# A change to a kernel

A Trainium2 kernel in Tile. Each change is traced through the code before it is run; then its result is given, and at the end why.

## The inputs

From the reference program:

~~~python
D_MODEL = 2048
BATCH = 1
SEQ = 256
DEPTH = 1
GRID_W = 64
MIX_W = D_MODEL
RWKV_W = MIX_W // 2
ATTN_W = MIX_W - RWKV_W
HEAD_DIM = 64
RWKV_HEADS = RWKV_W // HEAD_DIM
ATTN_Q_HEADS = ATTN_W // HEAD_DIM
ATTN_KV_HEADS = 4
KV_GROUPS = ATTN_Q_HEADS // ATTN_KV_HEADS
KV_W = ATTN_KV_HEADS * HEAD_DIM
DECAY_LORA = 96
AAA_LORA = 96
GATE_LORA = 256
GN_EPS = 64e-5
ROPE_THETA = 10000.0
ROPE_AXIS_DIM = HEAD_DIM // 2
Q_BLOCK = 128
NORM_EPS = 1e-6
PEER_HEADS = 8
PEER_KEY_DIM = 256
PEER_HALF = PEER_KEY_DIM // 2
N_KEYS = 128
N_EXPERTS = N_KEYS * N_KEYS
PEER_TOPK = 16
PEER_CHUNK = 128
RWKV_SPLITS = (RWKV_W, 2 * RWKV_W, 3 * RWKV_W,
               3 * RWKV_W + DECAY_LORA, 3 * RWKV_W + 2 * DECAY_LORA,
               3 * RWKV_W + 2 * DECAY_LORA + AAA_LORA, 3 * RWKV_W + 2 * DECAY_LORA + 2 * AAA_LORA)
RWKV_COLS = 3 * RWKV_W + 2 * DECAY_LORA + 2 * AAA_LORA + GATE_LORA
IN_SPLITS = (RWKV_COLS, RWKV_COLS + ATTN_W, RWKV_COLS + ATTN_W + KV_W)
def setup_inputs(seed: int = 0) -> dict:
    key = jax.random.key(seed)
    ks = jax.random.split(key, 32)
    L, D, C = DEPTH, D_MODEL, RWKV_W
    nrm = lambda k, shape, scale: jax.random.normal(k, shape, jnp.float32) * scale
    return {
        "x": nrm(ks[0], (BATCH, SEQ, D), 1.0),
        "w_in": nrm(ks[1], (L, D, IN_COLS), D ** -0.5),
        "mu_prev": jax.random.uniform(ks[2], (L, RWKV_COLS), jnp.float32, 0.0, 0.5),
        "mu_next": jax.random.uniform(ks[3], (L, RWKV_COLS), jnp.float32, 0.0, 0.5),
        "w0": jax.random.uniform(ks[4], (L, 2, C), jnp.float32, -6.0, -1.0),
        "w2": nrm(ks[5], (L, 2, DECAY_LORA, C), 0.5 * DECAY_LORA ** -0.5),
        "a0": nrm(ks[6], (L, 2, C), 0.1),
        "a2": nrm(ks[7], (L, 2, AAA_LORA, C), AAA_LORA ** -0.5),
        "g2": nrm(ks[8], (L, GATE_LORA, C), GATE_LORA ** -0.5),
        "k_k": 0.85 + nrm(ks[9], (L, C), 0.05),
        "k_a": 1.0 + nrm(ks[10], (L, C), 0.05),
        "r_k": nrm(ks[11], (L, RWKV_HEADS, HEAD_DIM), 0.1),
        "lnx_w": 1.0 + nrm(ks[12], (L, C), 0.02),
        "lnx_b": nrm(ks[13], (L, C), 0.01),
        "q_norm_w": 1.0 + nrm(ks[14], (L, HEAD_DIM), 0.02),
        "k_norm_w": 1.0 + nrm(ks[15], (L, HEAD_DIM), 0.02),
        "w_out": nrm(ks[16], (L, MIX_W, D), MIX_W ** -0.5),
        "norm1_w": 1.0 + nrm(ks[17], (L, D), 0.02),
        "norm2_w": 1.0 + nrm(ks[18], (L, D), 0.02),
        "w_pq": nrm(ks[19], (L, D, PEER_HEADS * PEER_KEY_DIM), D ** -0.5),
        "sub_keys": nrm(ks[20], (L, PEER_HEADS, 2, N_KEYS, PEER_HALF), PEER_HALF ** -0.5),
        "u_tab": nrm(ks[21], (L, N_EXPERTS, D), D ** -0.5),
        "v_tab": nrm(ks[22], (L, N_EXPERTS, D), 0.1),
        "normf_w": 1.0 + nrm(ks[23], (D,), 0.02),
    }
def setup_inputs(seed=0):
    import zlib
    import numpy as np
    out = dict(_drawn_inputs(seed))
    spreads = {}
    factors = {'w2': 5.91,
     'a0': 3.881,
     'k_k': 13.094,
     'k_a': 2.672,
     'lnx_w': 32.976,
     'lnx_b': 59.427,
     'q_norm_w': 8.0,
     'k_norm_w': 8.0,
     'norm1_w': 3.825,
     'norm2_w': 34.085,
     'normf_w': 8.29}
    for name, (base, spread) in spreads.items():
        noise = np.random.default_rng([zlib.crc32(name.encode()), seed]).standard_normal(out[name].shape)
        drawn = base * np.exp(spread * noise) if base else spread * noise
        out[name] = __import__('jax').numpy.asarray(drawn.astype(out[name].dtype))
    for name, factor in factors.items():
        out[name] = (out[name] * factor).astype(out[name].dtype)
    return out
~~~

## The kernel

This version passes the check below. Parts that the changes do not touch are left out, as marked.

~~~python
import numpy as np
import concourse.bass as bass
import concourse.tile as tile
from concourse import mybir
F = mybir.dt.float32
R = mybir.dt.float32r
BF = mybir.dt.bfloat16
U32 = mybir.dt.uint32
I32 = mybir.dt.int32
AF = mybir.ActivationFunctionType
OP = mybir.AluOpType
AX = mybir.AxisListType
PSUM = bass.MemoryType.PSUM
DRAM = bass.MemoryType.DRAM
PRM = {}
_o = 0
for _n, _w in (("mp", 30), ("mn", 30), ("w0", 16), ("a0", 16), ("kk", 8), ("ka", 8), ("rk", 8),
# ... lines 18 to 21 left out
CST = {}
_o = 0
for _n, _w in (("ident", 128), ("ones", 128), ("bones", 128), ("ml", 64), ("mr", 64),
               ("md", 32), ("h01", 2), ("carry", 256), ("iota", 128)):
    CST[_n] = (_o, _w)
    _o += _w
NCST = _o
RAWB = 4
# ... lines 30 to 35 stand in the diff
    def put(n, v):
        o, w = CST[n]
        c[:, o:o + w] = v.reshape(128, w)
    p = np.arange(128)
    h, l = p // 64, p % 64
    j = np.arange(64)
    put("ident", np.eye(128))
    put("ones", np.ones((128, 128)))
    put("bones", (h[:, None] == h[None]).astype(float))
    put("ml", (l[:, None] < j[None]).astype(float))
    put("mr", (l[:, None] <= j[None]).astype(float))
    put("md", -(l[:, None] % 32 < np.arange(32)[None]).astype(float))
    put("h01", np.stack([l < 32, l >= 32], 1).astype(float))
    put("carry", np.tile((np.arange(256) % 64 != 0).astype(float), (128, 1)))
    rot = np.zeros((128, 128))
    for q in range(128):
        b = q % 32
        if b < 16:
            rot[q + 16, q] = -1.0
        else:
            rot[q - 16, q] = 1.0
    swp = np.zeros((128, 128))
    swp[p, (p + 64) % 128] = 1.0
# ... lines 59 to 65 left out
    return c, np.concatenate([rot, swp, np.cos(ang), np.sin(ang)], 1).astype(np.float32)
def layout(i):
# ... lines 68 to 102 left out
    l2 = np.concatenate([f("w2")[0], f("a2")[0]], 0).reshape(4, 96, 4, 256)
# ... lines 104 to 112 left out
def body(tc, a, out, dbg={}):
    nc = tc.nc
    V, S, G, T = nc.vector, nc.scalar, nc.gpsimd, nc.tensor
    open_pools = []
    def pool(name, bufs=1, space=None, side=None):
        kw = {k: v for k, v in (("space", space), ("side", side)) if v is not None}
        if space is None or space == PSUM:
            kw["reuse_waits"] = "tile"
        c = tc.tile_pool(name=name, bufs=bufs, **kw)
        p = c.__enter__()
        open_pools.append((p, c))
        return p
# ... lines 125 to 131 left out
    def mm(o, l, r, start=True, stop=True):
        T.matmul(o, l, r, start=start, stop=stop, skip_group_check=True)
    def act(o, i, f=AF.Copy, **kw):
        S.activation(o, i, f, **kw)
    def tt(e, o, x, y, op):
        e.tensor_tensor(o, x, y, op=op)
# ... lines 138 to 141 left out
    C = lambda n: cst[:, CST[n][0]:CST[n][0] + CST[n][1]]
    Pm = lambda n, j=0, w=1: prm[:, PRM[n][0] + j:PRM[n][0] + j + w]
    ident, ones, bones = C("ident"), C("ones"), C("bones")
# ... lines 145 to 148 left out
    hw0 = der[:, 30:46]
    V.tensor_scalar(hw0, Pm("w0", 0, 16), 0.5, None, op0=OP.mult)
    ha0 = der[:, 46:62]
    V.tensor_scalar(ha0, Pm("a0", 0, 16), 0.5, None, op0=OP.mult)
    ka1 = der[:, 62:70]
    V.tensor_scalar(ka1, Pm("ka", 0, 8), -1.0, 1.0, op0=OP.mult, op1=OP.add)
# ... lines 155 to 157 left out
    rstdb = const.tile([128, 256], F)
# ... lines 159 to 167 left out
    def rsqrt(pool_, o, x, n, scale, add, guard=None):
        w = pool_.tile([128, 4, n], F, name=f"rs{n}")
        v, y, q, h = (w[:, j] for j in range(4))
        V.tensor_scalar(v, x, scale, add, op0=OP.mult, op1=OP.add)
        V.tensor_scalar(h.bitcast(I32), v.bitcast(I32), 1, None, op0=OP.logical_shift_right)
# ... lines 173 to 184 left out
    ps = pool("ps", 1, PSUM)
    NB = {"pr": 2, "pt": 1, "pc": 3}
    def bank(tag="pr"):
        return ps.tile([128, 512], F, name=tag, bufs=NB[tag])
    def pj(w=256):
        return pp.tile([128, w], F, name="pj")
    two = lambda p: p.rearrange("p (a b) -> p a b", a=2)
    stp = pool("st2")
    todo, raws, hl = [], {}, {}
    at_ = {"load": 0, "split": 0, "use": 0}
    def load_piece():
        i = at_["load"]
        raws[i] = stp.tile([128, 8, 128], F, name="raw", bufs=RAWB)
        todo[i][0](raws[i])
        at_["load"] += 1
    def split_piece():
        i = at_["split"]
        raw = raws.pop(i)
        H = stp.tile([128, 8, 128], R, name="wH", bufs=AHEAD + 1)
        L = stp.tile([128, 8, 128], R, name="wL", bufs=AHEAD + 1)
        act(H, raw)
        tt(todo[i][2], L, raw, H.bitcast(F), OP.subtract)
        hl[i] = (H, L)
        at_["split"] += 1
    def go():
        i = at_["use"]
        while at_["load"] < min(len(todo), i + AHEAD + RAWB):
            if at_["load"] >= at_["split"] + RAWB:
                split_piece()
            load_piece()
        while at_["split"] < min(len(todo), i + AHEAD + 1):
            split_piece()
        todo[i][1](*hl.pop(i))
        at_["use"] += 1
    def from_rows(src):
        return lambda raw: nc.sync.dma_start(raw, src)
    tasks = []
    def step():
        for t in list(tasks):
            if next(t, StopIteration) is StopIteration:
                tasks.remove(t)
    xp, done, zs, sgl_, tl_ = {}, set(), {}, [], []
# ... lines 227 to 240 stand in the diff
        V.scalar_tensor_tensor(zs[:, 1:], z[:, :-1], Pm("mp", n), zs[:, 1:], op0=OP.mult, op1=OP.add)
        V.scalar_tensor_tensor(zs[:, :-1], z[:, 1:], Pm("mn", n), zs[:, :-1], op0=OP.mult, op1=OP.add)
    def ev_lora(n, p):
        if n == 24:
            tl_.append(wk.tile([128, 4, 256], F, name="tl"))
        t = tl_[0][:, n - 24] if n < 28 else sgl[:, n - 28]
        yield from shift(n, p, t)
# ... lines 248 to 253 stand in the diff
    def ev_unit(n, p):
        nm, u, i = "rkv"[n // 8], n % 8 // 2, n % 2
        if i == 0:
            zs[nm, u] = wk.tile([128, 2, 256], F, name="z" + nm, bufs=2)
# ... lines 258 to 271 stand in the diff
                for b in range(2):
                    s = slice(b * 128, (b + 1) * 128)
# ... lines 274 to 280 stand in the diff
    def out_attn(n):
        def use(H, L):
            p = pj()
            for k in range(8):
                mm3(p, H[:, k], L[:, k], yS[0][:, 8 + k, 0], yS[0][:, 8 + k, 1], k == 0, k == 7)
            tasks.append(add_out([(n, p)]))
        return from_rows(a["wout"][n, :, 8:16, :]), use, V
# ... lines 288 to 296 left out
    def out_scan(m):
        def use(H, L):
            o = []
            for i in range(2):
                p = pj()
                for k in range(4):
                    mm3(p, H[:, 4 * i + k], L[:, 4 * i + k], yS[0][:, k, 0], yS[0][:, k, 1], k == 0, k == 3)
                o.append((2 * m + i, p))
            tasks.append(add_out(o))
        return two_rows(m, 0), use, V
    sqs = {}
    def square_sum(n):
        for b in range(2):
            mm(pss[:, b:b + 1], sqs[n][:, b * 128:(b + 1) * 128], ones[:, 0:1], n + b == 3, n == 15)
    def late(m):
        def use(H, L):
            for i in range(2):
                n = 2 * m + i
                p = bank()[:, :256] if n % 2 else pj()
# ... lines 316 to 337 left out
    def query(n, c):
        def use(H, L):
# ... lines 340 to 363 left out
        w = skp.tile([128, 128], F, name="mr", bufs=2)
# ... lines 365 to 367 left out
    def up(i, j, c, eng):
        def use(H, L):
            if c == 0:
                upp[i, j] = bank() if j else pj(512)
# ... lines 372 to 378 left out
        return from_rows(a["u"][2 * i + j, :, c:c + 8, :]), use, eng
    pd = {}
    def down(g, dc, e0, eng):
        last = g == 15 and dc == 3
        def part(b, e0, H, L):
            aH, aL = aHL[g]
            t = slice(b * 128, (b + 1) * 128)
            for e in range(2):
                mm3(pd[0][b], aH[:, e0 + e, t], aL[:, e0 + e, t], H[:, e], L[:, e], e0 + e == 0, e0 + e == 7)
        def use(H, L):
            H, L = (t.rearrange("p (e a) b -> p e (a b)", e=2) for t in (H, L))
            if e0 == 0:
                pd[0] = [bank("pc") for _ in range(2)]
            if last and e0 == 4:
                pd[1] = H, L
                return
            for b in range(2):
                if last and e0 == 6:
                    part(b, 4, *pd[1])
                part(b, e0, H, L)
                if e0 == 6:
                    o = acc[:, b, dc * 512:(dc + 1) * 512]
                    tt(V, o, pd[0][b], o, OP.add)
# ... lines 402 to 414 stand in the diff
    todo += [out_scan(m) for m in range(8)]
    NO = len(todo)
    todo += [late(m) for m in range(8)]
    todo += [query(n, c) for n in range(16) for c in (0, 8)]
    ups = [(i, j, c) for i in range(64) for j in range(2) for c in (0, 8)]
    eng_of = lambda: V if len(todo) % 3 == 0 else G
    for r, (i, j, c) in enumerate(ups[:4 * NSB]):
        todo.append(up(i, j, c, V if 9 <= r < ROUTE + 68 else G))
    for g in range(16):
        for dc in range(4):
            for e0 in range(0, 8, 2):
                todo.append(down(g, dc, e0, eng_of()))
        for x in ups[4 * NSB + 16 * g:4 * NSB + 16 * g + 16]:
            todo.append(up(*x, eng_of()))
# ... lines 429 to 434 left out
    pro = pool("pro", side="right")
    xrs = [pro.tile([128, 4, 256], F, name=f"xr{c}") for c in range(4)]
    def tokens(c):
        for k in range(4):
            n = 4 * c + k
            act(xS[:, n, 0], xrs[c][:, k], AF.Copy, scale=Pm("n1", n))
            V.scalar_tensor_tensor(xS[:, n, 1], xrs[c][:, k], Pm("n1", n), xS[:, n, 0].bitcast(F),
                                   op0=OP.mult, op1=OP.subtract)
    def squares(c):
        sq = pro.tile([128, 4, 256], F, name="xq", bufs=2)
        act(sq, xrs[c], AF.Square)
# ... lines 446 to 460 stand in the diff
    rstd = const.tile([128, 2, 1], F)
# ... lines 462 to 470 stand in the diff
            mm(pss[:, b:b + 1], sms[c][:, b * 128:(b + 1) * 128], ones[:, 0:1], c + b == 0, c == 3)
    rsqrt(const, rstd[:, :, 0], pss, 2, 1.0 / 2048, 1e-6)
    go()
    psb = bank("pt")[:, :256]
    for b in range(2):
        T.transpose(psb[:, b * 128:(b + 1) * 128], rstd.to_broadcast([128, 2, 128])[:, b], ident)
    act(rstdb, psb)
    step()
# ... lines 479 to 486 stand in the diff
        p = bank(bt)[:, :8].rearrange("p (b i h) -> p b i h", b=2, i=2)
        for b in range(2):
            for i in range(2):
                mm(p[:, b, i], sq[:, i, b * 128:(b + 1) * 128], bones[:, 0:128:64], b + i == 0, True)
        rsqrt(pl, s1, p.rearrange("p b i h -> p (b i h)"), 8, scale, add, guard)
    def headspread(s2, s1, bt="pr"):
        p = two(bank(bt))
        for i in range(2):
            for b in range(2):
                T.transpose(p[:, i, b * 128:(b + 1) * 128],
                            s2[:, 4 * b + 2 * i:4 * b + 2 * i + 2].rearrange("p h n -> p (h n)"), ident)
        return p
    def widen(pl, s1, name, bufs=1):
        s2 = pl.tile([128, 8, 64], F, name=name, bufs=bufs)
        act(s2, s1[:, :, None].to_broadcast([128, 8, 64]))
        return s2
    D2 = [dr.tile([4, 128, 4, 8, 64], F, name=f"D{u}") for u in range(4)]
    DV = [dr.tile([4, 128, 4, 64], F, name=f"V{u}") for u in range(4)]
    own = [slice(0, 64), slice(64, 128)]
    oth = own[::-1]
    Ptp = [wk.tile([128, 4, 65], F, name=f"Pt{i}") for i in range(2)]
    for i in range(2):
        V.memset(Ptp[i][:, :, 0:1], 1.0)
    def rev(t, d):
        return t[:, ::-1] if d else t
    c4 = lambda t: t.rearrange("p (c n) -> p c n", n=64)
    bc4 = lambda n, s: C(n)[s, None, :].to_broadcast([C(n)[s].shape[0], 4, C(n).shape[1]])
    ALL = slice(0, 128)
    tri, pcs, kks, ksums, los = {}, {}, {}, {}, {}
    def heads_of(u):
        if u % 2 == 0:
            k = u // 2
            tri[k] = (ldp.tile([128, 32, 32], F, name="L21", bufs=2), ldp.tile([128, 32, 32], F, name="Ld"))
# ... lines 520 to 526 stand in the diff
        yield
# ... lines 528 to 537 stand in the diff
            while not ((9 + 2 * u,) in done and (u < 2 or ("P", u - 2) in done)):
# ... lines 539 to 633 stand in the diff
                V.scalar_tensor_tensor(ksum[:, i], ksum[:, i], rkh[:, 2 * u + i:2 * u + i + 1], zr[:, i],
                                       op0=OP.mult, op1=OP.mult)
            yield
            p = bank()
            mm(p, bones, ksum)
            tt(V, yb[:, 2 * u:2 * u + 2], two(p), zv, OP.mult)
            done.add(("P", u))
    f32 = lambda t: t.rearrange("p a b -> p (a b)")
    inv = {}
    def inverse(k):
        Ld = tri[k][1]
        tt(V, Ld, Ld, C("md")[:, :, None].to_broadcast([128, 32, 32]), OP.mult)
        yield
        Ts = hole(0, [128, 32, 32])
        V.transpose(f32(Ts), f32(Ld))
        yield
        tm = hole(2, [128, 1024])
        for r in range(1, 31):
            o = tm[:, :(31 - r) * r].rearrange("p (t c) -> p t c", c=r)
            tt(V, o, Ts[:, r + 1:, r:r + 1].to_broadcast([128, 31 - r, r]),
               Ts[:, r:r + 1, :r].to_broadcast([128, 31 - r, r]), OP.mult)
# ... lines 655 to 663 left out
    def merge(k):
        L21 = tri[k][0]
        T1, T2 = inv[k]
        for j, u in enumerate((2 * k, 2 * k + 1)):
            TT = hole(2, [128, 16, 64])
            g = slice(16 * j, 16 * j + 16)
            for x in range(2):
                act(TT[:, :, 32 * x:32 * x + 32], T2[:, :, g].rearrange("p t g -> p g t"), AF.Copy,
                    scale=C("h01")[:, x:x + 1])
            p = bank().rearrange("p (g n) -> p g n", n=32)
            for i in range(16):
                for h in range(2):
                    mm(p[64 * h + 32:64 * h + 64, i], L21[64 * h:64 * h + 32, 16 * j + i],
                       T1[64 * h:64 * h + 32, :, 16 * j + i])
            G1 = hole(4, [128, 16, 32])
            for h in range(2):
                s = slice(64 * h + 32, 64 * h + 64)
                act(G1[s], p[s])
            yield
            p = bank().rearrange("p (g n) -> p g n", n=32)
            for i in range(16):
                for h in range(2):
                    s = slice(64 * h + 32, 64 * h + 64)
                    mm(p[64 * h:64 * h + 32, i], G1[s, i], T2[s, :, 16 * j + i])
            for h in range(2):
                s = slice(64 * h, 64 * h + 32)
                act(TT[s, :, 32:64], p[s])
            for ch in range(4):
                nc.sync.dma_start(D2[u][:, :, ch, 7].rearrange("c p n -> p c n"), TT[:, 4 * ch:4 * ch + 4])
            yield
# ... lines 694 to 745 stand in the diff
                yield
            yield from qk_block(g, Pm("qn"))
            done.add(("qk", g))
    pes, pts, sms_, pys = {}, {}, {}, {}
    def scores(e):
        at2 = pools["at2"]
# ... lines 752 to 763 stand in the diff
        pes[e] = at2.tile([128, 2, 256], F, name="pe", bufs=2)
        for b in range(2):
            act(pes[e][:, b], p[:, b], AF.Exp, scale=0.125, bias=mx[:, b:b + 1],
                accum_out=sms_[g][:, b, hq:hq + 1])
    def turned(e):
        p = two(bank())
        pe = pes.pop(e)
        for sb in range(2):
            for b in range(2):
                T.transpose(p[:, sb, b * 128:(b + 1) * 128], pe[:, b, sb * 128:(sb + 1) * 128], ident)
        pts[e] = pools["at2"].tile([128, 2, 256], F, name="pt", bufs=2)
        act(pts[e], p)
    def values(e):
        g, hq = divmod(e, 4)
        if hq == 0:
            pys[g] = bank("pt").rearrange("p (b a n) -> p b a n", a=4, n=64)
# ... lines 780 to 786 stand in the diff
            V.reciprocal(sms_[g], sms_[g])
# ... lines 788 to 794 stand in the diff
            if e > 1:
                values(e - 2)
            if 0 < e < 17:
                turned(e - 1)
            if e < 16:
                while ("qk", g) not in done:
                    yield
                scores(e)
            yield
    def attended():
        for g in range(4):
            while not (g in yA and yS):
                yield
            y = yA[g].rearrange("p b a n -> p b (a n)")
            p = two(bank())
            for j in range(2):
                for b in range(2):
                    T.transpose(p[:, j, b * 128:(b + 1) * 128], y[:, b, j * 128:(j + 1) * 128], ident)
            s = slice(8 + 2 * g, 10 + 2 * g)
            act(yS[0][:, s, 0], p)
            tt(V, yS[0][:, s, 1], p, yS[0][:, s, 0].bitcast(F), OP.subtract)
            yield
        done.add("A")
    QD = nc.scalar
    heads8 = [(j, ch, h) for j in range(2) for ch in range(4) for h in range(2)]
    p8 = lambda: bank("pc").rearrange("p (j c n) -> p j c n", j=2, c=4)
    def chunk_load(us, c):
        PK = [pools["ck"].tile([128, 4, 8, 64], F, name="PK", bufs=4) for _ in us]
        VV = pools["ck"].tile([128, 2, 4, 2, 64], F, name="VV", bufs=2)
        for j, u in enumerate(us):
            QD.dma_start(PK[j], D2[u][c])
            for h in range(2):
                QD.dma_start(VV[oth[h], j, :, h], DV[u][(c + h) % 4, oth[h]])
        return PK, VV
    def chain(k):
        us, Pc = (2 * k, 2 * k + 1), pcs[k]
        rwc = pools["rwc"]
        heads = heads8
        y = ldp.tile([128, 32, 32], F, name="L21", bufs=2)
        y = y.rearrange("p (j i a) b -> p j i (a b)", j=2, i=2).rearrange("p j i (c n) -> p j i c n", n=64)
        N = None
        nxt = chunk_load(us, 0)
        yield
        for c in range(4):
# ... lines 839 to 848 stand in the diff
                mm(pX[own[h], j, ch], PK[j][r, ch, h], VV[r, j, ch, h])
            X = rwc.tile([128, 2, 4, 64], F, name="X")
            act(X, pX)
            yield
            pY = p8()
            if c:
                for j, ch, h in heads:
                    mm(pY[own[h], j, ch], N[own[h], j, ch], PK[j][own[h], ch, 6], j + ch == 0, False)
            pU = p8()
            for j, ch, h in heads:
                mm(pU[own[h], j, ch], PK[j][own[h], ch, 7], X[own[h], j, ch])
            act(VV[own[0], :, :, 0], pU[own[0]], AF.Copy, scale=-1.0)
            V.tensor_scalar(VV[own[1], :, :, 1], pU[own[1]], -1.0, None, op0=OP.mult)
            yield
            if c < 3:
                pN = p8()
                for j, ch, h in heads:
                    mm(pN[own[h], j, ch], PK[j][:, ch, 4 + h], VV[:, j, ch, h])
                N2 = rwc.tile([128, 2, 4, 64], F, name="N", bufs=2)
                pcb = Pc[:, :, :, c:c + 1].to_broadcast([128, 2, 4, 64])
                if c:
# ... lines 870 to 875 stand in the diff
            if c < 2:
                act(yf, pY[:, :, 0:2])
                act(yw, pY[:, :, 2:4])
            else:
                tt(V, yf, pY[:, :, 0:2], yf, OP.add)
                tt(V, yw, pY[:, :, 2:4], yw, OP.add)
# ... lines 882 to 888 stand in the diff
        done.add(("C", k))
    def epilogue(u, y):
        rwc = pools["rwc"]
        j_ = u % 2
        g2 = rwc.tile([128, 2, 256], F, name=f"g2{j_}")
        nc.sync.dma_start(g2, a["g2"][u])
        p = bank("pc")
        mm(p, bones, y)
        V.scalar_tensor_tensor(y, two(p), -1.0 / 64, y, op0=OP.mult, op1=OP.add)
        q = rwc.tile([128, 2, 256], F, name="N", bufs=2)
        act(q, y, AF.Square)
        yield
        s1 = rwc.tile([128, 8], F, name=f"s1{j_}")
        headsum(rwc, q, s1, 1.0 / 64, 64e-5, bt="pc")
        s2 = widen(rwc, s1, "N", 2)
        yield
        tt(V, y, y, headspread(s2, s1, bt="pc"), OP.mult)
        for i in range(2):
            j = 2 * u + i
            act(y[:, i], y[:, i], AF.Identity, scale=Pm("lw", j), bias=Pm("lb", j))
        p = bank("pc")
        for i in range(2):
            for k in range(2):
                mm(p[:, i * 256:(i + 1) * 256], g2[:, k, i * 128:(i + 1) * 128], sgl[:, k], k == 0, k == 1)
# ... lines 913 to 918 stand in the diff
        act(yS[0][:, s, 0], y)
        tt(V, yS[0][:, s, 1], y, yS[0][:, s, 0].bitcast(F), OP.subtract)
    def chains():
        for k in range(2):
            while not (("M", k) in done and "ck" in pools):
                yield
            yield from chain(k)
    x2T = []
    x2 = lambda n: x2T[n // 4][:, n % 4]
    yS = []
    def reorder():
# ... lines 930 to 936 stand in the diff
            yield
# ... lines 938 to 944 stand in the diff
        if i == NX and not yS:
            yS.append(actp.tile([128, 16, 2, 256], R, name="xy"))
        if NX <= i < NA:
            ok = "A" in done and bool(x2T)
# ... lines 949 to 956 stand in the diff
    close(pools["ck"], pools["rwc"], pools["at2"], at, ldp, yB)
    close(yp)
    accp = pool("accp", side="right")
    hhp = pool("hhp", side="right")
    hh = hhp.tile([128, 16, 2, 256], R, name="hh")
    tk = pool("tk", side="right")
    skp = pool("skp", side="right")
    s2p = pool("s2p", side="right")
    pss = bank("pc")
# ... lines 966 to 968 left out
    for m in range(8):
        go()
# ... lines 971 to 974 left out
    rb2 = const.tile([128, 256], F, name="rstdb")
# ... lines 976 to 978 left out
    def sums(h, b):
        v, w = val[:, b, 2 * h], val[:, b, 2 * h + 1]
        cd = cds[h, b] = tk.tile([128, 80], F, name="cd", bufs=3)
        act(cd[:, 0:16], w, AF.Identity, bias=v[:, 0:1])
        for i in range(1, 8):
            act(cd[:, 8 + 8 * i:16 + 8 * i], w[:, 0:8], AF.Identity, bias=v[:, i:i + 1])
        act(cd[:, 72:80], v[:, 8:16], AF.Identity, bias=w[:, 0:1])
    def second():
        for h, b in list(cds):
            w = tk.tile([128, 80], F, name="mr2", bufs=2)
# ... lines 989 to 1018 left out
    SX.append(actp.tile([128, 16, 2, 256], F, name="xy"))
    def turn(b, c):
# ... lines 1021 to 1030 left out
        V.tensor_reduce(gs, gt, axis=AX.X, op=OP.add)
# ... lines 1032 to 1036 left out
        V.tensor_scalar(row, bx, 3, None, op0=OP.logical_shift_right)
        V.tensor_scalar(col, bx, 7, None, op0=OP.bitwise_and)
        mx, i0, g8 = (tk.tile([128, 128], F, name=n) for n in ("mx", "i0", "g8"))
        act(mx, bx, AF.Relu, bias=shift[:, 0:1])
        act(i0, row, AF.Relu, bias=shift[:, 1:2])
        act(g8, row, AF.Abs, bias=shift[:, 1:2])
        act(g8, g8, AF.Relu, bias=shift[:, 2:3], scale=-8.0)
# ... lines 1044 to 1104 left out
    for _ in parts:
# ... lines 1106 to 1160 left out
        act(fo, fo, AF.Copy, scale=rf)
# ... lines 1162 to 1217 left out
    for g in range(16):
        nxt = ready(g + 1) if g < 15 else iter(())
# ... lines 1220 to 1227 left out
        for _ in nxt:
# ... lines 1229 to 1231 left out
        if g == 10:
            for c in range(4):
                nfb.append(sp[0].tile([128, 512], F, name="S"))
# ... lines 1235 to 1250 left out
~~~

## The check

Each version is built for the chip and then run in the instruction-level simulator with its race detector on. The run must end, and the outputs must be finite and agree with the reference within bounds. A version can fail by a data race, a semaphore race, a deadlock, NaN or inf, wrong values, a read of memory that it has not written, or a refusal by the build. The simulator fills memory that was never written with NaN and refuses most reads of bytes that still belong to an earlier tile. Tile gives a tile its slot at its first write; tiles of one tag take their slots in the order in which the code first writes them, while other ready work may be reordered; a deadlock over slots is found when the kernel is built.

## Change 1, to the kernel above

~~~diff
--- before.py
+++ after.py
@@ -30,6 +30,7 @@
 NSB = 26
 AHEAD = 3
 ROUTE = 21
+IRATE = (3, 4)
 EXPC = float(np.exp(-0.5))
 def constants():
     c = np.zeros((128, NCST), np.float32)
@@ -227,14 +228,14 @@
     def x_block(n, c, evict):
         def use(H, L):
             if c == 0:
-                xp[n] = pj()
+                xp[n] = bank()[:, :256] if n == 24 else pj()
             for k in range(8):
                 mm3(xp[n], H[:, k], L[:, k], xS[:, c + k, 0], xS[:, c + k, 1], c + k == 0, c + k == 15)
             if c:
                 tasks.append(evict(n, xp.pop(n)))
         return from_rows(a["win"][n, :, c:c + 8, :]), use, V
     def shift(n, p, zs):
-        z = wk.tile([128, 256], F, name="z", bufs=2)
+        z = pools.get("at2", wk).tile([128, 256], F, name="z", bufs=2)
         tt(V, z, p, rstdb, OP.mult)
         act(zs, z, AF.Identity, scale=c0[:, n:n + 1])
         yield
@@ -248,6 +249,8 @@
         yield
         if n < 26:
             act(t, t, AF.Tanh)
+        if n == 27:
+            done.add("tl")
         elif n > 27:
             act(t, t, AF.Tanh, scale=0.5)
             G.tensor_scalar(t, t, 0.5, 0.5, op0=OP.mult, op1=OP.add)
@@ -258,14 +261,18 @@
         yield from shift(n, p, zs[nm, u][:, i])
         done.add((n,))
     def ev_attn(n, p):
-        tt(V, zA[:, (n - 30) // 2, n % 2], p, rstdb, OP.mult)
+        g = (n - 30) // 2
+        if g not in zA:
+            zA[g] = (at if g in (0, 4) else pools["at2"]).tile([128, 2, 256], F, name=f"zA{g}")
+        tt(V, zA[g][:, n % 2], p, rstdb, OP.mult)
         done.add((n,))
         yield
-    pv2 = []
+    pv2, vA, zA, pools = [], [], {}, {}
     def v_piece(c):
         def use(H, L):
             if c == 0:
                 pv2.extend(pj() for _ in range(2))
+                vA.append(at.tile([128, 2, 256], F, name="vA"))
             H, L = (t.rearrange("p (a b) n -> p a (b n)", b=2) for t in (H, L))
             for k in range(4):
                 kk_ = 4 * c + k
@@ -274,7 +281,7 @@
                     mm3(pv2[b], xS[:, kk_, 0, s], xS[:, kk_, 1, s], H[:, k], L[:, k], kk_ == 0, kk_ == 15)
             if c == 3:
                 for b in range(2):
-                    act(vA[:, b], pv2[b], AF.Identity, scale=rstd[:, b])
+                    act(vA[0][:, b], pv2[b], AF.Identity, scale=rstd[:, b])
                 done.add("V")
         return (lambda raw: nc.sync.dma_start(raw.rearrange("p (a b) n -> p a (b n)", b=2),
                                               a["wv"][:, 4 * c:4 * c + 4, :])), use, V
@@ -402,13 +409,15 @@
                     if g == 15:
                         finish(b, dc, o)
         return from_rows(a["v"][g, dc, :, e0:e0 + 2].rearrange("p e (a b) -> p (e a) b", a=4)), use, eng
-    blocks = [(n, ev_lora) for n in range(24, 30)]
+    blocks = [(8, ev_unit), (9, ev_unit)] + [(n, ev_lora) for n in range(24, 28)]
     for u in range(4):
-        blocks += [(b + 2 * u + i, ev_unit) for b in (8, 0, 16) for i in range(2)]
+        blocks += [(b + 2 * u + i, ev_unit) for b in (8, 0, 16)[u == 0:] for i in range(2)]
     blocks += [(n, ev_attn) for n in (38, 39, 30, 31)]
     todo += [x_block(n, c, ev) for n, ev in blocks for c in (0, 8)]
     todo += [v_piece(c) for c in range(4)]
+    NQ = len(todo)
     todo += [x_block(n, c, ev_attn) for n in range(32, 38) for c in (0, 8)]
+    todo += [x_block(n, c, ev_lora) for n in (28, 29) for c in (0, 8)]
     NX = len(todo)
     todo += [out_attn(n) for n in range(16)]
     NA = len(todo)
@@ -446,15 +455,16 @@
         sm = pro.tile([128, 256], F, name="xs", bufs=4)
         V.tensor_reduce(sm, sq.rearrange("p k t -> p t k"), axis=AX.X, op=OP.add)
         return sm
-    for c in range(4):
+    nc.sync.dma_start(xrs[0], a["xT"][:, 0:4, :])
+    load_piece()
+    for c in range(1, 4):
         nc.sync.dma_start(xrs[c], a["xT"][:, 4 * c:4 * c + 4, :])
-        if c == 1:
+        if c > 1:
             load_piece()
-    load_piece()
     nc.sync.dma_start(cst, a["cst"])
     tokens(0)
+    split_piece()
     tokens(1)
-    split_piece()
     tokens(2)
     split_piece()
     tokens(3)
@@ -462,9 +472,11 @@
     dr = pool("dr", 1, DRAM)
     wk = pool("wk", 1)
     go()
+    go()
     sms = [squares(0), squares(1)]
     go()
     sms += [squares(2), squares(3)]
+    go()
     pss = bank("pt")[:, 0:2]
     for c in range(4):
         for b in range(2):
@@ -479,8 +491,6 @@
     close(pro)
     ldp = pool("ldp", 1, side="right")
     at = pool("at", side="right")
-    zA = at.tile([128, 5, 2, 256], F, name="zA")
-    vA = at.tile([128, 2, 256], F, name="vA")
     go()
     step()
     def headsum(pl, sq, s1, scale, add, guard=None, bt="pr"):
@@ -520,7 +530,7 @@
             pcs[k] = ldp.tile([128, 2, 4, 4], F, name="Pc", bufs=2)
         zk = zs["k", u]
         kk = kks[u] = wk.tile([128, 2, 256], F, name="kk", bufs=2)
-        kq = wk.tile([128, 2, 256], F, name="kq")
+        kq = ksums[u] = wk.tile([128, 2, 256], F, name="ks", bufs=2)
         for i in range(2):
             act(kk[:, i], zk[:, i], AF.Copy, scale=Pm("kk", 2 * u + i))
         act(kq, kk, AF.Square)
@@ -528,10 +538,10 @@
         s1 = wk.tile([128, 8], F, name="s1")
         headsum(wk, kq, s1, 1.0, 0.0, 1e12)
         yield
-        s2 = widen(wk, s1, "kq")
+        s2 = kq.rearrange("p i t -> p (i t)").rearrange("p (g n) -> p g n", n=64)
+        act(s2, s1[:, :, None].to_broadcast([128, 8, 64]))
         yield
         tt(V, kk, kk, headspread(s2, s1), OP.mult)
-        ksums[u] = wk.tile([128, 2, 256], F, name="ks", bufs=2)
         done.add(("head", u))
     def all_heads():
         for u in range(4):
@@ -539,95 +549,111 @@
                 yield
             yield from heads_of(u)
             yield
-    def operands(u, i):
-        zk, zr, zv = (zs[n, u] for n in "krv")
-        kk, ksum, Pc = kks[u], ksums[u], pcs[u // 2][:, u % 2]
+    def operands(u, i, d):
+        zk, kk, ksum, Pc = zs["k", u], kks[u], ksums[u], pcs[u // 2][:, u % 2]
         L21, Ld = tri[u // 2]
         tl = tl_[0]
         tile_ = lambda shape, n: wk.tile(shape, F, name=f"{n}{i}")
-        for d in range(2):
-            ch = 2 * d + i
-            j = 2 * u + i
-            lo = los[u, d]
-            p = bank()
-            mm(p[:, :256], lo[:, 0, i * 128:(i + 1) * 128], tl[:96, d])
-            mm(p[:, 256:], lo[:, 1, i * 128:(i + 1) * 128], tl[:96, 2 + d])
-            sg, av, a2 = (tile_([128, 256], n) for n in ("sg", "av", "a2"))
-            act(sg, p[:, :256], AF.Tanh, scale=0.5, bias=hw0[:, d * 8 + j:d * 8 + j + 1])
-            act(av, p[:, 256:], AF.Tanh, scale=0.5, bias=ha0[:, d * 8 + j:d * 8 + j + 1])
-            G.tensor_scalar(sg, sg, 0.5, 0.5, op0=OP.mult, op1=OP.add)
-            G.tensor_scalar(av, av, 0.5, 0.5, op0=OP.mult, op1=OP.add)
-            G.tensor_scalar(a2, av, Pm("ka", j), ka1[:, j:j + 1], op0=OP.mult, op1=OP.add)
-            vp = tile_([128, 5, 64], "vp")
-            G.tensor_copy(vp[:, 1:5], c4(rev(zv[:, i], d)))
-            G.tensor_copy(vp[:, 0], c4(rev(zv[:, i], d))[:, 3])
-            yield
-            cs = tile_([128, 256], "cs")
-            V.tensor_tensor_scan(cs, C("carry"), rev(sg, d), 0.0, op0=OP.mult, op1=OP.add)
-            Pt = Ptp[i]
-            iP = tile_([128, 256], "iP")
-            act(Pt[:, :, 1:], c4(cs), AF.Exp, scale=-EXPC)
-            act(iP, cs, AF.Exp, scale=EXPC)
-            act(Pc[:, ch], Pt[:, :, 64])
-            tt(V, av, kk[:, i], av, OP.mult)
-            kd = ksum[:, i] if d == 0 else a2
-            tt(V, kd, zk[:, i], a2, OP.mult)
-            yield
-            AK = tile_([128, 4, 2, 64], "AK")
-            pk = tile_([128, 4, 7, 64], "pk")
+        ch = 2 * d + i
+        j = 2 * u + i
+        lo = los[u, d]
+        p = bank()
+        mm(p[:, :256], lo[:, 0, i * 128:(i + 1) * 128], tl[:96, d])
+        mm(p[:, 256:], lo[:, 1, i * 128:(i + 1) * 128], tl[:96, 2 + d])
+        sg, av, a2 = (tile_([128, 256], n) for n in ("sg", "av", "a2"))
+        act(sg, p[:, :256], AF.Tanh, scale=0.5, bias=hw0[:, d * 8 + j:d * 8 + j + 1])
+        act(av, p[:, 256:], AF.Tanh, scale=0.5, bias=ha0[:, d * 8 + j:d * 8 + j + 1])
+        G.tensor_scalar(sg, sg, 0.5, 0.5, op0=OP.mult, op1=OP.add)
+        G.tensor_scalar(av, av, 0.5, 0.5, op0=OP.mult, op1=OP.add)
+        G.tensor_scalar(a2, av, Pm("ka", j), ka1[:, j:j + 1], op0=OP.mult, op1=OP.add)
+        yield
+        yield
+        cs = tile_([128, 256], "cs")
+        V.tensor_tensor_scan(cs, C("carry"), rev(sg, d), 0.0, op0=OP.mult, op1=OP.add)
+        Pt = Ptp[i]
+        iP = tile_([128, 256], "iP")
+        act(Pt[:, :, 1:], c4(cs), AF.Exp, scale=-EXPC)
+        act(iP, cs, AF.Exp, scale=EXPC)
+        act(Pc[:, ch], Pt[:, :, 64])
+        tt(V, av, kk[:, i], av, OP.mult)
+        kd = ksum[:, i] if d == 0 else a2
+        tt(V, kd, zk[:, i], a2, OP.mult)
+        yield
+        yield
+        while not {(1 + 2 * u,), (17 + 2 * u,)} <= done:
+            yield
+        zr, zv = zs["r", u], zs["v", u]
+        AK = tile_([128, 4, 3, 64], "AK")
+        pk = tile_([128, 4, 7, 64], "pk")
+        tt(V, AK[:, :, 0], c4(rev(av, d)), c4(iP), OP.mult)
+        tt(V, AK[:, :, 1], c4(rev(kd, d)), c4(iP), OP.mult)
+        act(AK[own[1], :, 2], AK[own[1], :, 0])
+        tt(V, pk[:, :, 0], c4(rev(kk[:, i], d)), Pt[:, :, 0:64], OP.mult)
+        tt(V, pk[:, :, 6], c4(rev(zr[:, i], d)), Pt[:, :, 1:], OP.mult)
+        if d:
+            tt(V, ksum[:, i], ksum[:, i], kd, OP.add)
+        vp = tile_([128, 5, 64], "vp")
+        G.tensor_copy(vp[:, 1:5], c4(rev(zv[:, i], d)))
+        G.tensor_copy(vp[:, 0], c4(rev(zv[:, i], d))[:, 3])
+        half.add((u, i, d))
+        yield
+        yield
+        vf = vp.rearrange("p c n -> p (c n)")
+        p = bank()
+        for w in range(4):
+            T.transpose(p[:, w * 128:(w + 1) * 128], vf[:, w * 64:w * 64 + 128], ident)
+        Ah = [[AK[s, c, h:h + 2].rearrange("p a n -> p (a n)") for h, s in enumerate(own)] for c in range(4)]
+        ph = [bank("pc").rearrange("p (c n) -> p c n", c=4) for _ in own]
+        for c in range(4):
             for h, s in enumerate(own):
-                tt(V, AK[s, :, h], c4(rev(av, d))[s], c4(iP)[s], OP.mult)
-                tt(V, AK[s, :, 1 - h], c4(rev(kd, d))[s], c4(iP)[s], OP.mult)
-                tt(V, pk[s, :, h], c4(rev(kk[:, i], d))[s], Pt[s, :, 0:64], OP.mult)
-            tt(V, pk[:, :, 6], c4(rev(zr[:, i], d)), Pt[:, :, 1:], OP.mult)
-            if d:
-                tt(V, ksum[:, i], ksum[:, i], kd, OP.add)
-            yield
-            vf = vp.rearrange("p c n -> p (c n)")
-            p = bank()
-            for w in range(4):
-                T.transpose(p[:, w * 128:(w + 1) * 128], vf[:, w * 64:w * 64 + 128], ident)
-            ph = [bank("pc").rearrange("p (c n) -> p c n", c=4) for _ in own]
-            for c in range(4):
-                for h, s in enumerate(own):
-                    mm(ph[h][:, c], AK[s, c].rearrange("p a n -> p (a n)"), pk[s, c, h:7:6 - h])
-            pa = bank("pt")
-            for c in range(4):
-                T.transpose(pa[:, c * 128:(c + 1) * 128], AK[:, c].rearrange("p a n -> p (a n)"), ident)
-            p = p.rearrange("p (w h n) -> p w h n", w=4, h=2)
-            Vm = tile_([128, 4, 64], "Vm")
-            for h in range(2):
-                act(Vm[oth[h]], p[oth[h], :, h])
-            nc.sync.dma_start(DV[u][:, :, ch].rearrange("w p n -> p w n"), Vm)
-            yield
-            g = 16 * (u % 2) + 4 * ch
+                mm(ph[h][:, c], Ah[c][h], pk[s, c, 0:7:6])
+        pa = bank("pt").rearrange("p (c h n) -> p c h n", c=4, h=2)
+        for c in range(4):
             for h, s in enumerate(own):
-                p = ph[h]
-                tt(V, pk[oth[h], :, h], p[oth[h], :, 0:64], bc4("ml", oth[h]), OP.mult)
-                tt(V, pk[:, :, 2 + h], p[:, :, 64:128], bc4("mr", ALL), OP.mult)
-                act(L21[64 * h:64 * h + 32, g:g + 4], p[64 * h:64 * h + 32, :, 32:64], AF.Copy, scale=-1.0)
-                for b in range(2):
-                    q = slice(64 * h + 32 * b, 64 * h + 32 * b + 32)
-                    act(Ld[q, :, g:g + 4], p[q, :, 32 * b:32 * b + 32].rearrange("p g t -> p t g"))
-            act(pk[:, :, 4:6], pa.rearrange("p (c h n) -> p c h n", c=4, h=2))
-            nc.sync.dma_start(D2[u][:, :, ch, 0:7].rearrange("c p x n -> p c x n"), pk)
-            yield
+                T.transpose(pa[:, c, h], Ah[c][h], ident[s, s])
+        p = p.rearrange("p (w h n) -> p w h n", w=4, h=2)
+        Vm = tile_([128, 4, 64], "Vm")
+        for h in range(2):
+            act(Vm[oth[h]], p[oth[h], :, h])
+        nc.sync.dma_start(DV[u][:, :, ch].rearrange("w p n -> p w n"), Vm)
+        yield
+        yield
+        g = 16 * (u % 2) + 4 * ch
+        for h, s in enumerate(own):
+            p = ph[h]
+            tt(V, pk[oth[h], :, 1], p[oth[h], :, 0:64], bc4("ml", oth[h]), OP.mult)
+            tt(V, pk[:, :, 2 + h], p[:, :, 64:128], bc4("mr", ALL), OP.mult)
+            act(L21[64 * h:64 * h + 32, g:g + 4], p[64 * h:64 * h + 32, :, 32:64], AF.Copy, scale=-1.0)
+            for b in range(2):
+                q = slice(64 * h + 32 * b, 64 * h + 32 * b + 32)
+                act(Ld[q, :, g:g + 4], p[q, :, 32 * b:32 * b + 32].rearrange("p g t -> p t g"))
+        act(pk[:, :, 4:6], pa)
+        D = D2[u][:, :, ch].rearrange("c p x n -> p c x n")
+        nc.sync.dma_start(D[own[0], :, 0:7], pk[own[0]])
+        for x, y in ((slice(0, 1), slice(1, 2)), (slice(1, 2), slice(0, 1)), (slice(2, 7), slice(2, 7))):
+            nc.sync.dma_start(D[own[1], :, x], pk[own[1], :, y])
+        fin[u] = fin.get(u, 0) + 1
+    half = set()
     fin = {}
-    def lane(i):
+    def operand_tasks():
+        last = {}
         for u in range(4):
-            while not (("head", u) in done and (17 + 2 * u,) in done and (1 + 2 * u,) in done):
+            while not (("head", u) in done and "tl" in done):
                 yield
-            if i == 0:
-                for d in range(2):
-                    los[u, d] = wk.tile([96, 2, 256], F, name=f"lo{d}")
-                    nc.sync.dma_start(los[u, d], a["l2"][u][:, d::2])
-            for _ in range(1 + 2 * i):
-                yield
-            yield from operands(u, i)
-            fin[u] = fin.get(u, 0) + 1
+            for d in range(2):
+                los[u, d] = wk.tile([96, 2, 256], F, name=f"lo{d}")
+                nc.sync.dma_start(los[u, d], a["l2"][u][:, d::2])
+            for d in range(2):
+                for i in range(2):
+                    while i in last and last[i] not in half:
+                        yield
+                    last[i] = (u, i, d)
+                    tasks.append(operands(u, i, d))
+                    for _ in range(3):
+                        yield
     def bonuses():
         for u in range(4):
-            while fin.get(u, 0) < 2:
+            while fin.get(u, 0) < 4:
                 yield
             ksum, zr, zv = ksums[u], zs["r", u], zs["v", u]
             for i in range(2):
@@ -694,52 +720,47 @@
         done.add(("M", k))
     def inverses():
         for k in range(2):
-            while ("P", 2 * k + 1) not in done:
+            while fin.get(2 * k + 1, 0) < 4:
                 yield
-            rate = (3, 4)[k]
+            rate = IRATE[k]
             for n, _ in enumerate(inverse(k)):
                 if n % rate == rate - 1:
                     yield
             yield
             yield from merge(k)
-    def late_pools():
-        pools["at2"] = pool("at2", side="right")
-        rope = pools["at2"].tile([128, 768], F, name="rope")
-        nc.sync.dma_start(rope, a["rope"])
-        for n, (s, e) in {"rot": (0, 128), "swp": (128, 256), "cos": (256, 512), "sin": (512, 768)}.items():
-            RP[n] = rope[:, s:e]
-        kW.append(pools["at2"].tile([128, 2, 256], F, name="kW"))
-    pools, RP, kW = {}, {}, []
+    rope = at.tile([128, 768], F, name="rope")
+    nc.sync.dma_start(rope, a["rope"])
+    RP = {"rot": rope[:, 0:128], "swp": rope[:, 128:256], "cos": rope[:, 256:512], "sin": rope[:, 512:768]}
+    kW = at.tile([128, 2, 256], F, name="kW")
     c2 = lambda n: RP[n][:, None, :].to_broadcast([128, 2, 256])
     def qk_block(n, w):
-        at2 = pools["at2"]
-        z = zA[:, n]
-        q = at2.tile([128, 2, 256], F, name="aq")
+        z = zA[n]
+        q = at.tile([128, 2, 256], F, name="aq")
         act(q, z, AF.Square)
         act(z, z, AF.Copy, scale=w)
         yield
-        s1 = at2.tile([128, 8], F, name="s1")
-        headsum(at2, q, s1, 1.0 / 64, 1e-6)
-        yield
-        s2 = widen(at2, s1, "aq")
+        s1 = at.tile([128, 8], F, name="s1")
+        headsum(at, q, s1, 1.0 / 64, 1e-6)
+        yield
+        s2 = widen(at, s1, "aq")
         yield
         tt(V, z, z, headspread(s2, s1), OP.mult)
         yield
         p = bank()
         mm(p, RP["rot"], z)
-        q = at2.tile([128, 2, 256], F, name="aq")
+        q = at.tile([128, 2, 256], F, name="aq")
         tt(V, q, two(p), c2("sin"), OP.mult)
         tt(V, z, z, c2("cos"), OP.mult)
         yield
         tt(V, z, z, q, OP.add)
         yield
     def all_qk():
-        while not ({(38,), (39,)} <= done and "at2" in pools):
+        while not {(38,), (39,)} <= done:
             yield
         yield from qk_block(4, Pm("kn"))
         p = bank()
-        mm(p, RP["swp"], zA[:, 4])
-        act(kW[0], two(p))
+        mm(p, RP["swp"], zA[4])
+        act(kW, two(p))
         yield
         for g in range(4):
             while not {(30 + 2 * g,), (31 + 2 * g,)} <= done:
@@ -752,12 +773,12 @@
         g, hq = divmod(e, 4)
         i, h = divmod(hq, 2)
         s = slice(64 * h, 64 * h + 64)
-        kt = zA[s, 4, g // 2] if g % 2 == h else kW[0][s, g // 2]
+        kt = (zA[4] if g % 2 == h else kW)[s, g // 2]
         if hq == 0:
             sms_[g] = at2.tile([128, 2, 4], F, name="sm", bufs=2)
         p = two(bank())
         for b in range(2):
-            mm(p[:, b], zA[s, g, i, b * 128:(b + 1) * 128], kt)
+            mm(p[:, b], zA[g][s, i, b * 128:(b + 1) * 128], kt)
         mx = at2.tile([128, 2], F, name="mx", bufs=2)
         V.tensor_reduce(mx, p, axis=AX.X, op=OP.max)
         V.tensor_scalar(mx, mx, -0.125, None, op0=OP.mult)
@@ -780,7 +801,7 @@
         py, pt = pys[g], pts.pop(e)
         for b in range(2):
             for sb in range(2):
-                mm(py[:, b, hq], pt[:, sb, b * 128:(b + 1) * 128], vA[:, sb, g * 64:(g + 1) * 64],
+                mm(py[:, b, hq], pt[:, sb, b * 128:(b + 1) * 128], vA[0][:, sb, g * 64:(g + 1) * 64],
                    sb == 0, sb == 1)
         if hq == 3:
             yA[g] = pools["at2"].tile([128, 2, 4, 64], F, name="yA")
@@ -788,7 +809,7 @@
             tt(V, yA[g], py, sms_[g][:, :, :, None].to_broadcast([128, 2, 4, 64]), OP.mult)
     yA = {}
     def attend():
-        while not (NX <= at_["use"] + 2 and ("P", 3) in done and "V" in done and ("qk", 0) in done):
+        while not ("at2" in pools and "V" in done and ("qk", 0) in done):
             yield
         for e in range(18):
             g, hq = divmod(e, 4)
@@ -839,10 +860,6 @@
             PK, VV = nxt
             if c < 3:
                 nxt = chunk_load(us, c + 1)
-            if c:
-                act(VV[own[0], :, :, 0], N[own[0]])
-                V.tensor_copy(VV[own[1], :, :, 1], N[own[1]])
-                yield
             pX = p8()
             for j, ch, h in heads:
                 r = ALL if c else oth[h]
@@ -870,6 +887,8 @@
                     tt(V, N2, pN, N, OP.add)
                 tt(V, N2, N2 if c else pN, pcb, OP.mult)
                 N = N2
+                for h in range(2):
+                    V.tensor_copy(nxt[1][own[h], :, :, h], N[own[h]])
             for j, ch, h in heads:
                 mm(pY[own[h], j, ch], VV[:, j, ch, h], PK[j][:, ch, 2 + h], not c, True)
             yf, yw = y[:, :, :, c], y[:, :, :, 3 - c, ::-1]
@@ -882,7 +901,7 @@
             yield
         es = [epilogue(u, y[:, j].rearrange("p a c n -> p a (c n)")) for j, u in enumerate(us)]
         for _ in es[0]:
-            next(es[1])
+            next(es[1], None)
             yield
         for _ in es[1]:
             pass
@@ -913,6 +932,8 @@
         gt = rwc.tile([128, 2, 256], F, name=f"g2{j_}")
         act(gt, two(p))
         yield
+        while not yS:
+            yield
         tt(V, y, y, yb[:, 2 * u:2 * u + 2], OP.add)
         tt(V, y, y, gt, OP.mult)
         s = slice(2 * u, 2 * u + 2)
@@ -930,7 +951,7 @@
         while ("P", 3) not in done:
             yield
         close(wk)
-        late_pools()
+        pools["at2"] = pool("at2", side="right")
         pools["rwc"] = pool("rwc", 1)
         pools["ck"] = pool("ck")
         while ("M", 1) not in done:
@@ -938,7 +959,8 @@
         for k in range(4):
             x2T.append(hole(k, [128, 4, 256]))
             nc.sync.dma_start(x2T[k], a["xT"][:, 4 * k:4 * k + 4])
-    tasks += [all_heads(), lane(0), lane(1), bonuses(), inverses(), reorder(), all_qk(), attend(), attended(), chains()]
+    tasks += [all_heads(), operand_tasks(), bonuses(), inverses(), reorder(), all_qk(), attend(), attended(), chains()]
+    slots = 0
     while at_["use"] < NO or ("C", 1) not in done:
         i = at_["use"]
         ok = i < NO
@@ -949,8 +971,13 @@
         elif NA <= i < NO:
             ok = ("C", 0) in done
         for u in range(2, 4):
-            if 12 + 12 * u < i < NX and ("P", u - 2) not in done:
+            if 8 + 12 * u < i < NX and ("P", u - 2) not in done:
                 ok = False
+        if NQ < i < NX and "at2" not in pools:
+            ok = False
+        slots += 1
+        if "at2" in pools and i < NX and slots % 2:
+            ok = False
         if ok:
             go()
         step()
~~~

### Trace

1. Hunks in diff order.
 - `IRATE` names the old rates (3, 4).
 - `x_block`: block 24 accumulates in a "pr" bank. `shift`: `z` comes from at2 once that pool exists, else wk.
 - `ev_lora`: adds `done.add("tl")` at n == 27.
 - `ev_attn`, `v_piece`: `zA` is a dict of tiles, `vA` a list.
 - `blocks`: 8 and 9 first, then 24..27. Blocks 28 and 29 move to the end, after 32..37; `NQ` is added.
 - Prologue: load and split order, two more `go()`.
 - `heads_of`: "kq" merges into "ks".
 - `operands`: split by direction; AK [128,4,3,64]; pk slots and D2 stores change; launcher `operand_tasks`.
 - `inverses` waits on `fin`. Rope, kW and qk scratch move to `at`.
 - `attend` waits for at2. `chain` copies N into the next VV early. `epilogue` gains `while not yS`. The main loop gets new gates.

2. `ev_lora` branches. For n = 24 or 25 the Tanh runs; the following `if n == 27 ... elif n > 27` is false. For 26 nothing runs, for 27 "tl" is set, for 28 and 29 the sigmoid form runs. Tasks 24..27 have equal yield counts and are listed in order, so the earlier `tl` slices are written before "tl" is set. Closed.

3. Prologue. Three loads and two splits precede the first `go()`, within RAWB = 4 and AHEAD + 1 = 4. Four `go()` finish blocks 8 and 9 in two `pj` tiles; the fifth starts block 24 in "pr". No evict runs until `step()`, after `act(rstdb, psb)`. Does `pt` clash? `pss` is last read by `rsqrt`, before `psb`. Closed.

4. Piece indices. 8, 9 and 24..27 are pieces 0..11; u = 0 takes 12..19, u = 1 20..31, u = 2 32..43, u = 3 44..55; attention 56..63; v 64..67; NQ = 68. Gate `8 + 12 * u < i` gives 32 and 44: only the c = 0 half passes, and it writes no "z" tile. `NQ < i` lets piece 68 (block 32, c = 0) through and holds 69 until at2 exists, so `pools["at2"]` in `ev_attn` is found. Blocks 32..37 are pieces 68..79, block 28 is 80 and 81, block 29 is 82 and 83, NX = 84.

5. `operands` lane reuse. A successor starts once its predecessor is in `half`, i.e. after the last reads of av, a2, iP and Pt. Its AK and pk writes come four steps after its start; the predecessor's last pk read (the D2 stores) is earlier. Closed by the `half` wait and the paired yields.

6. pk and AK layout. Head 0 takes AK slots 0 and 1 (av, kd); head 1 slots 1 and 2 (kd, av), as the old `1 - h` gave. `pk[s, c, 0:7:6]` takes slots 0 and 6. The masked product goes to `pk[oth[h], :, 1]`. Storing partitions 64..127 with slots 0 and 1 swapped gives the old D2 order. The transposes use `ident[s, s]`, and slice h = 1 starts at partition 64 on both operands. Closed.

7. `inverses` at `fin == 4`. Does Ld of k = 1 overwrite Ld of k = 0 early? With (1,1,1) finishing at step t, `inverse(0)` traces its multiply and its transpose at t+1 (rate 3). (2,0,0) is launched at least three steps after (1,1,1), so its Ld writes come no earlier than t+3. Closed.

8. `chain`. `nxt[1]` is chunk c+1's VV; the DMA fills `oth[h]` and the copies fill `own[h]`, with the old slots 0 and 1. Closed.

9. Who writes `sgl`, and before which read? The writer is `ev_lora`: `t = tl_[0][:, n - 24] if n < 28 else sgl[:, n - 28]`, n = 28 and 29. Those pieces used to be among the first twelve. Now they are 80..83, behind `if NQ < i < NX and "at2" not in pools`, and issued on alternate iterations through `slots % 2`. The reader is `epilogue`: `mm(p[...], g2[:, k, ...], sgl[:, k], k == 0, k == 1)`.

10. Does `while not yS` cover that read? `yS` is appended at i == NX, after block 29's last piece, so it would help. But it stands after `act(gt, two(p))` and the next `yield`; the `sgl` matmul is earlier. Nothing else in the printed `epilogue`, `chain` or `chains` waits for 28 or 29: `chains` waits only for `("M", k)` and "ck".

11. Count from the step that opens at2 and "ck" (`reorder`, after `("P", 3)`). At that step i is at most 69. Piece 81, which queues block 28's evict, is the 13th `go()` from 69; on alternate iterations that is about 25 iterations, and block 29's about 29.
 `chain(0)` yields once after the first load and three times per chunk: 13. `epilogue` reads `sgl` in its third part, two yields later, so the matmul is traced about 15 steps after `chain(0)` starts.

12. Could `chain(0)` start late enough, 10 to 16 steps after at2? That depends on `("M", 0)`. By hand, with loop iterations as T: "tl" near T = 7; `fin[0]` = 4 near 28; `fin[1]` = 4 near 40, so `inverse(0)` starts near 41. `operand_tasks` spaces launches three steps apart; (3,1,1) starts near 61 and `fin[3]` = 4 near 69, so `("P", 3)` and at2 fall near 71, with i already stopped at 69.
 `inverse(0)` then has some 30 steps at three inner yields each, about 90. Its printed part has two yields and a loop of 30 rounds; the loop's yields stand in left-out lines. At one or two per round it ends in 11 to 21 steps, and `merge` adds about five. Even at three per round the finish is near T = 77. So `chain(0)` starts between about T = 72 and 78, the `sgl` read is traced near 87 to 93, and the first `sgl` write near 97 or later.

13. What follows? Tile takes dependencies from the order of the code, so the matmul gets no read-after-write edge on writers traced later. Reordering by the scheduler cannot supply values to a read placed before the only write of that tile. The tile has had no write, hence no slot or contents of its own. This is an unwritten read rather than a race: the later write is at most a write after read.

14. Remaining places. `zA[4]` and `kW` are written before `("qk", 0)`; `vA` before "V". `at` gains about 1 KiB, wk nets to about zero, and at2 takes zA1..3 and z while giving up rope, kW and aq; pool totals involve left-out lines, so no sum is formed. "pt" after at2 serves only `pys`, so no hold cycle is seen.

15. Weighing. The `sgl` read fails on every schedule, since it is fixed by trace order; its margin is some ten steps and rests on a hand count of yields with one left-out loop. The rest closes. The forecast is a read of `sgl` before blocks 28 and 29 have written it; its form may be a refusal of the unwritten read or NaN.

Verdict before the run: it reads memory that it has not written, or goes out of bounds (chance of passing: 12 in 100).

### Result

The version deadlocked.

~~~text
DeadlockException: Deadlock detected!
Tile yA_5442 (needed by I-5444, InstTensorTensor from kernel.py::138) is waiting for a slot of tag 'yA' (without tag= or offset=, a tile's tag is its name) of pool 'at2' (bufs=1); all of that tag's slots are held by yA_5107.
Tile pt_5465 (needed by I-5466, InstMatmult from kernel.py::134) is waiting for a slot of tag 'pt' (without tag= or offset=, a tile's tag is its name) of pool 'ps' (bufs=1); all of that tag's slots are held by pt_5144.
Tile raw_5570 (needed by I-5571, InstDMACopy from kernel.py::221) is waiting for a slot of tag 'raw' (without tag= or offset=, a tile's tag is its name) of pool 'st2' (bufs=4); all of that tag's slots are held by raw_5323, raw_5366, raw_5408, raw_5486.
If the tiles on a line above must be live at the same time, raise bufs= for their tag or give some of them another tag.
  line 1274, in kernel: with tile.TileContext(nc, schedule_with_timeline_sim=True) as tc:
~~~

## Trying a fix

`yA` has one slot. `values` for g = 1 writes yA_5442 from pt_5144 while yA_5107 (g = 0) awaits `attended`, which waits for `yS`, set only at i == NX. The change made `attend` start once "at2" exists, so later heads are traced first. pt_5465, the g = 2 bank, waits for pt_5144, and the transposes freeing yA_5107 are traced later, behind that bank's matmuls on PE. The raw line is likely the tail. A repair can trace those transposes before the next `yA` write. Waiting in `attend` costs no SBUF, unlike more buffers. Steps 9 to 12 also show `epilogue` reading `sgl` unguarded; `yS` precedes block 29's final sigmoid, so that read needs its own marker.

~~~diff
--- before.py
+++ after.py
@@ -255,4 +255,6 @@
             act(t, t, AF.Tanh, scale=0.5)
             G.tensor_scalar(t, t, 0.5, 0.5, op0=OP.mult, op1=OP.add)
+            if n == 29:
+                done.add("sgl")
     def ev_unit(n, p):
         nm, u, i = "rkv"[n // 8], n % 8 // 2, n % 2
@@ -814,4 +816,6 @@
         for e in range(18):
             g, hq = divmod(e, 4)
+            while e > 8 and e % 4 == 1 and ("A", e // 4 - 2) not in done:
+                yield
             if e > 1:
                 values(e - 2)
@@ -832,4 +836,5 @@
                 for b in range(2):
                     T.transpose(p[:, j, b * 128:(b + 1) * 128], y[:, b, j * 128:(j + 1) * 128], ident)
+            done.add(("A", g))
             s = slice(8 + 2 * g, 10 + 2 * g)
             act(yS[0][:, s, 0], p)
@@ -926,4 +931,6 @@
             j = 2 * u + i
             act(y[:, i], y[:, i], AF.Identity, scale=Pm("lw", j), bias=Pm("lb", j))
+        while "sgl" not in done:
+            yield
         p = bank("pc")
         for i in range(2):
~~~

At e = 9, 13 and 17 the reads of groups 0, 1 and 2 are now traced before `values` writes the next `yA`. No "pr" bank is held during that wait, and reaching NX depends on neither `attend` nor `chain`. The `sgl` wait stands before its "pc" bank, and both epilogues pass it together. No space is added. Left-out slot lifetimes, such as those of `hole`, could still hide a second fault, but the visible cycle is cut. Chance of passing: 77 in 100.

The patched version failed with a data race.

~~~text
PsumBankConflict: PSUM bank conflict (core 0): PE WRITE(pt_1141) and the earlier PE WRITE(pt_1141) both use PSUM bank 2, partitions 0-31, and nothing orders them: the earlier instruction is PE instruction #611 and engine PE is only synchronized with PE instructions through #526. PSUM collision: two Tensor Engine matmuls from different row tiles (stationary operands at SBUF partitions 0 and 64, tiling mode 64x128) write the same PSUM bank quadrant (partitions 0-127 and 0-127) without ordering. The PE array runs different row tiles of one tiling mode concurrently; on trn2 this is NRT error 1004 (PSUM_COLLISION) at 4 or more fp32 columns per matmul and silently wrong sums at 1-2 columns. Order the two with a semaphore wait, or put them on different banks. (neuron-cc's scheduler fences such pairs, in a pass concourse does not run; Tile serializes the accesses to each PSUM bank.)
[cut]
~~~

### A second try, on top of the first

The first fault is gone: the deadlock no longer shows, and the run reached a race it hid. In `operands`, each `T.transpose(pa[:, c, h], Ah[c][h], ident[s, s])` takes 64 partitions starting at 0 for h = 0 and at 64 for h = 1, and both write the one "pt" bank pa on all 128 partitions. That is the message's mode 64x128, rows 0 and 64, tile pt_1141. The Trainium skill's PSUM page says such row tiles collide and software must order them; queue order is not enough. The change set it off by replacing one 128-partition transpose. `ph` already gives each head its own bank. Using all 128 rows, with identity columns selecting the head, keeps one bank; it needs AK slot 2 written on partitions 0 to 63 too.

~~~diff
--- before.py
+++ after.py
@@ -590,5 +590,5 @@
         tt(V, AK[:, :, 0], c4(rev(av, d)), c4(iP), OP.mult)
         tt(V, AK[:, :, 1], c4(rev(kd, d)), c4(iP), OP.mult)
-        act(AK[own[1], :, 2], AK[own[1], :, 0])
+        act(AK[:, :, 2], AK[:, :, 0])
         tt(V, pk[:, :, 0], c4(rev(kk[:, i], d)), Pt[:, :, 0:64], OP.mult)
         tt(V, pk[:, :, 6], c4(rev(zr[:, i], d)), Pt[:, :, 1:], OP.mult)
@@ -613,5 +613,5 @@
         for c in range(4):
             for h, s in enumerate(own):
-                T.transpose(pa[:, c, h], Ah[c][h], ident[s, s])
+                mm(pa[:, c, h], AK[:, c, h:h + 2].rearrange("p a n -> p (a n)"), ident[:, s])
         p = p.rearrange("p (w h n) -> p w h n", w=4, h=2)
         Vm = tile_([128, 4, 64], "Vm")
~~~

All eight writes to pa now use the full row range, so no two row tiles meet in that bank. Column block h still receives slots h and h + 1 of head h; the other head is multiplied by zero, and its values are finite, at most about exp(39) times ordinary factors. No slot or bank is added. The remaining risks are a further fault behind this one, or rounding in the identity product, which should be negligible. Chance of passing: 80 in 100.

The patched version passed the check.

The last run confirms that the collision in pa is gone and that no further fault followed; the patched version was not run on a chip. The two patches cure the deadlock and the race. They give up part of the early attention, since `attend` now stops at e = 9 until `yS` exists, and `epilogue` also waits earlier. The `sgl` wait closes a gap that the printed code shows, but no run tested it alone.

## Why change 1 failed

The message and the stated slot order decide the first fault: a tag with one slot cannot serve a second tile before the last reader of the first, so that reader has to be traced early enough, or at least need nothing that waits behind that slot. The message names only the waits for `yA`, for the PSUM "pt" bank and for `raw`; the link back to the transposes of yA_5107, which are traced behind the g = 2 matmuls on PE, is inferred from the code. The old `NX <= at_["use"] + 2` protected `yA` by starting `attend` beside `yS`.

The second fault rests on another rule, from the Trainium skill's PSUM page and the second message: two row tiles of one tiling mode may not write one bank and quadrant at the same time. Tile gives two TensorE accesses to one bank of one tile only queue order. Before the change, one transpose per chunk over `AK[:, c]` used all 128 rows, so the bank met a single row tile.

On a chip. The build stops while the instructions are being ordered, so no program exists and nothing reaches a chip.

The trace in hindsight. Step 14 draws a false conclusion: "'pt' after at2 serves only `pys`, so no hold cycle is seen." It never followed `yA`, whose single slot and `yS` wait were printed. Step 1 recorded "`attend` waits for at2", and no step asked what the removed `NX` wait had protected. At two loop iterations per piece, 69 to 84 is about 30 iterations, while group 1's `yA` comes nine `attend` yields after its start, plus the `qk` waits.

Step 6 has the layout right but its "Closed" is false: it noted `ident[s, s]` and the start at partition 64, and did not ask which bank the two heads' row tiles write. The run after the first try stopped there.

Step 15's "The rest closes" is false for both reasons, and its forecast named another fault than the one that stopped the build. Its "fails on every schedule" rests, through steps 11 and 12, on a hand count through a left-out loop. The missing wait on blocks 28 and 29 before the `sgl` matmul is real in the printed code, but its failure was never run; the patched version adds that wait through the "sgl" mark.

To carry over. When a change lets a producer task start earlier, list each tile it makes from a tag with few slots, and check that the tile's last reader is traced before the producer asks for the next slot, or at least needs nothing that waits behind that slot. Include the PSUM tile whose release depends on that write. When it splits a TensorE operation by partition range, check that the resulting row tiles do not write one PSUM bank and quadrant without an order.
